# A change to a kernel

A Trainium2 kernel in raw Bass. Each change is traced through the code before it is run; then its result is given, and at the end why.

## The inputs

From the reference program:

~~~python
D_MODEL = 1024
BATCH = 1
SEQ = 512
DEPTH = 2
HEAD_DIM = 64
SB_HEADS = 4
MLA_HEADS = 4
RWKV_HEADS = 8
SB_WIDTH = SB_HEADS * HEAD_DIM
MLA_WIDTH = MLA_HEADS * HEAD_DIM
RWKV_WIDTH = RWKV_HEADS * HEAD_DIM
MIX_WIDTH = SB_WIDTH + MLA_WIDTH + RWKV_WIDTH
MLA_Q_LORA = 192
MLA_KV_LORA = 128
MLA_NOPE_DIM = 64
MLA_ROPE_DIM = 32
MLA_V_DIM = HEAD_DIM
ROPE_THETA = 10000.0
RWKV_DECAY_LORA = 64
RWKV_AAA_LORA = 64
RWKV_GATE_LORA = 128
RWKV_GN_EPS = 64e-5
SB_COLS = 3 * SB_WIDTH
MLA_COLS = MLA_Q_LORA + MLA_KV_LORA + MLA_ROPE_DIM
RWKV_COLS = 3 * RWKV_WIDTH + RWKV_DECAY_LORA + RWKV_AAA_LORA + RWKV_GATE_LORA
IN_COLS = SB_COLS + MLA_COLS + RWKV_COLS
D_FF = 2816
CONV_WIDTH = 3
Q_BLOCK = 128
LN_EPS = 1e-5
RMS_EPS = 1e-6
DEEPNORM_ALPHA = (2 * DEPTH) ** 0.25
DEEPNORM_BETA = (8 * DEPTH) ** -0.25
N_MIXERS = 2
N_LAYERS_A = (DEPTH + N_MIXERS - 1) // N_MIXERS
N_LAYERS_B = DEPTH // N_MIXERS
LRU_WIDTH = D_MODEL
LRU_HEADS = 4
CONV_WIDTH_2 = 4
LRU_C = 8.0
def setup_inputs(seed=0):
    out = dict(first_inputs(seed))
    for name, value in second_inputs(seed + 1).items():
        if name != "x":
            out[name + "_2"] = value
    return out
def setup_inputs(seed=0):
    import zlib
    import numpy as np
    out = dict(_drawn_inputs(seed))
    spreads = {}
    factors = {'mla_q_norm': 8.0,
     'mla_kv_norm': 8.0,
     'rwkv_w2': 8.0,
     'rwkv_a0': 7.211,
     'rwkv_k_k': 5.611,
     'rwkv_k_a': 4.78,
     'rwkv_gn_g': 8.0,
     'rwkv_gn_b': 8.0,
     'ffn_conv_b': 8.0,
     'norm_mix_g_2': 3.414,
     'lru_b_y_2': 8.0,
     'lru_b_in_2': 5.911,
     'lru_conv_b_2': 5.516,
     'lru_b_a_2': 8.0,
     'lru_b_x_2': 8.0,
     'lru_b_out_2': 22.199,
     'norm_ffn_g_2': 3.641,
     'pool_scale_2': 4.137}
    for name, (base, spread) in spreads.items():
        noise = np.random.default_rng([zlib.crc32(name.encode()), seed]).standard_normal(out[name].shape)
        drawn = base * np.exp(spread * noise) if base else spread * noise
        out[name] = __import__('jax').numpy.asarray(drawn.astype(out[name].dtype))
    for name, factor in factors.items():
        out[name] = (out[name] * factor).astype(out[name].dtype)
    return out
~~~

## The kernel

This version passes the check below. Parts that the changes do not touch are left out, as marked.

~~~python
from contextlib import ExitStack, contextmanager
import numpy as np
import concourse.bass as bass
from concourse import mybir
F32 = mybir.dt.float32
F32R = mybir.dt.float32r
I32 = mybir.dt.int32
ALU = mybir.AluOpType
ACT = mybir.ActivationFunctionType
AX_X = mybir.AxisListType.X
P = 128
S = 512
D = 1024
KT = D // P
CHUNK = KT * P
BLOCKS = S // P
DEPTH = 2
HD = 64
# ... lines 19 to 28 left out
C_MLA, C_SB, C_WAG = 0, 3, 9
C_UP, C_LORA = 11, 14
C_KRV = (13,) + tuple(range(15, 26))
C_WO = 26
C_FFN = []
# ... lines 34 to 37 left out
LC = _s
# ... lines 39 to 45 left out
XH2, XL2 = 32, 23
def uses_before(s, parity, special, both=()):
    return sum(1 for c in range(s) if c in both or (c % 2 == parity and c not in special))
BOTH1 = tuple(range(C_WO, C_WO + KT))
USES1 = [uses_before(LC, p, SPECIAL1, BOTH1) for p in range(2)]
class Place:
# ... lines 52 to 59 left out
    def bank(self, s, parity):
# ... lines 61 to 73 left out
    at, out = 0, {}
# ... lines 75 to 79 left out
V2, NV2 = columns(VECS2)
# ... lines 81 to 83 left out
VC, NVC = columns(CONSTS)
def constants():
# ... lines 86 to 102 left out
    inv = 1.0 / (np.float32(10000.0) ** (np.arange(0, 32, 2, dtype=np.float32) / np.float32(32)))
# ... lines 104 to 111 left out
def pool_bands():
# ... lines 113 to 116 left out
        for count in (np.full_like(t, win), np.minimum(t + 1, win)):
            out.append(np.where(inside, np.float32(1) / count.astype(np.float32), 0.0) - (t == s))
# ... lines 119 to 125 stand in the diff
    return k - (k > 7)
class Chain:
# ... lines 128 to 132 left out
        wait = self.apart or type(self.eng).wait_ge
# ... lines 134 to 142 left out
def build(nc, x_in, stream, mod_stream, vecs1, vecs2, consts, bands, c_rows, out):
    ctx = ExitStack()
    with ctx:
# ... lines 146 to 148 left out
        def at(name, shape, offset, dt=F32):
# ... lines 150 to 157 left out
        xh_at = top[0]
        xh = sb("xh", [P, KT, S], F32R)
        xl_at = top[0]
        xl = sb("xl", [P, KT, S], F32R)
# ... lines 162 to 164 left out
        cst = sb("cst", [P, NVC])
# ... lines 166 to 168 left out
        pv2 = sb("pv2", [P, NV2])
        cond = sb("cond", [P, D])
        mod = sb("mod", [P, DEPTH, 48])
        small = sb("small", [P, 16, 8])
# ... lines 173 to 180 left out
        norm_sum = at("norm_sum", [P, S], krv_at)
        norm_sq = at("norm_sq", [P, S], krv_at + 2048)
        sq = at("sq", [P, 2, S], krv_at + 4096)
        nt = at("nt", [P, 2, S], krv_at + 12288)
# ... lines 185 to 250 left out
        inv = at("inv", [P, 32, 32], at0)
# ... lines 252 to 275 left out
        shift_h = rg("shift_h", [P, 8], F32R)
        shift_l = rg("shift_l", [P, 8], F32R)
# ... lines 278 to 285 left out
        aux = [ctx.enter_context(nc.psum_tensor(f"aux{i}", [P, S], F32)) for i in range(6)]
        def sem(name):
            return ctx.enter_context(nc.semaphore(name))
        def const(name, rows=slice(0, P), n=None, off=0):
            n = n if n is not None else dict(CONSTS)[name]
            return cst[rows, VC[name] + off:VC[name] + off + n]
        def vec(name, t, rows=slice(0, P)):
            return pv[rows, bass.ds(V1[name] + t, 1)]
        def vec2(name, t):
            return pv2[:, bass.ds(V2[name] + t, 1)]
# ... lines 296 to 305 left out
        bank_free = [sem("bank0_read"), sem("bank1_read")]
        mod_landed = [sem("mod_landed0"), sem("mod_landed1")]
        mod_done, mod_out = sem("mod_done"), sem("mod_out")
        cond_sig, cond_ready = sem("cond_sig"), sem("cond_ready")
        xh_ready, xl_ready = sem("xh_ready"), sem("xl_ready")
        dve_chain, act_chain, pool_chain = sem("dve_chain"), sem("act_chain"), sem("pool_chain")
        sq_ready, sums_tile, sums_pe = sem("sq_ready"), sem("sums_tile"), sem("sums_pe")
        var_ready, sd_ready, stat_ready, rows_pe = (sem("var_ready"), sem("sd_ready"),
                                                    sem("stat_ready"), sem("rows_pe"))
        mean_ready, mean_pe, centred_x = sem("mean_ready"), sem("mean_pe"), sem("centred_x")
        n_mul, n_aff, xl_pool = sem("n_mul"), sem("n_aff"), sem("xl_pool")
# ... lines 317 to 347 left out
        wo_pe, sq_added = sem("wo_pe"), sem("sq_added")
# ... lines 349 to 354 left out
        lam_a, fold_ready = sem("lam_a"), sem("fold_ready")
        xc_ready, ax_read, a_ready = sem("xc_ready"), sem("ax_read"), sem("a_ready")
# ... lines 357 to 360 left out
        band_landed, shift_hi, shift_ready = (sem("band_landed"), sem("shift_hi"),
                                              sem("shift_ready"))
        zshift_pe, zshift_ready = sem("zshift_pe"), sem("zshift_ready")
        z_pe, z_out, pool_pe, sq_pe = sem("z_pe"), sem("z_out"), sem("pool_pe"), sem("sq_pe")
        out_tile, out_done = sem("out_tile"), sem("out_done")
# ... lines 366 to 375 left out
        LORA_BANKS = (aux[4], aux[5], aux[2], aux[3])
# ... lines 377 to 396 left out
        def wait_apart(eng, sem, value):
            eng.wait_ge(sem, value)
            eng.nop(nofuse=True)
        block = ctx.enter_context(nc.Block())
        @block.sync
        def _(sp):
# ... lines 403 to 421 left out
            first = C_FFN[0][0]
            with sp.Fori(0, DEPTH) as layer:
                n0 = layer * LC + 2
# ... lines 425 to 450 left out
        def _(pe):
# ... lines 452 to 487 left out
            def shared_low(tile_at, pool_at):
                def wait(k):
                    if k in POOL_LOW:
                        pe.wait_ge(xl_pool, pool_at + POOL_LOW.index(k) + 1)
                    else:
                        before = sum(1 for t in POOL_LOW if t < k)
                        pe.wait_ge(xl_ready, tile_at + k - before + 1)
                return wait
            def paired(pl, s, q, tile, order, h=xh, l=xl):
                done = []
                for k in order:
                    tile(k)
                    done.append(k)
                    for j in range(2):
                        if len(done) == 1 and len(order) == KT:
                            pe.wait_ge(lo_done, pl.chunk(s + j) + 1)
                            pe.wait_ge(bank_free[j], pl.use(s + j))
                        m = triple(s + j, k, h, l)
                        if len(done) == len(order):
                            m.then_inc(pe_chunk, 1)
                        elif len(order) == KT and k < 4 and set(range(4)) <= set(done):
                            m.then_inc(pe_half, 1)
                for j in range(2):
                    pe.wait_ge(lo_half, 2 * q + j + 1)
                    pe.wait_ge(bank_free[j], pl.use(s + j, 1))
                    for k in range(KT):
                        if k == 4:
                            pe.wait_ge(lo_done, pl.chunk(s + j, 1) + 1)
                        m = triple(s + j, k, h, l)
                    m.then_inc(pe_chunk, 1)
# ... lines 518 to 522 left out
            def section(pl, s, count, h, l, tiles=KT, tile_sem=None, tile_at=0):
                for j in range(2):
                    dense(pl, s + j, 0, h, l, tiles, tile_sem if j == 0 else None, tile_at)
                if count > 2:
# ... lines 527 to 535 stand in the diff
            def rows(bank, n):
                for t in range(BLOCKS):
                    m = pe.matmul(bank[:, t * P:(t + 1) * P],
                                  stat[:, n, t:t + 1].to_broadcast([P, P]),
                                  const("ident"), start=True, stop=True)
# ... lines 541 to 551 stand in the diff
                for n, _, last in parts:
                    if n == 0:
                        pe.wait_ge(bank_free[1], tail)
                    else:
                        pe.wait_ge(sq_ready, 8 * k + 8)
                    m = add(n, last, False, True)
                m.then_inc(sums_pe, 1)
                if k == 6:
                    return
                if centred:
                    pe.wait_ge(mean_ready, k + 1)
                    rows(aux[5], 0).then_inc(mean_pe, 1)
                pe.wait_ge(stat_ready, k + 1)
                rows(aux[4], 2).then_inc(rows_pe, 1)
# ... lines 566 to 758 left out
            def inverses(L):
                def product(n, b):
# ... lines 761 to 763 left out
                    for p in range(4):
                        for e in range(2):
                            for c in range(2):
                                r, h = HALVES[c], 2 * p + e
                                first = slice(HD * c, HD * c + 32)
# ... lines 769 to 887 left out
            def group_var(L, b):
                pe.wait_ge(u_read1, L * 4 + min(b + 3, 3) + 1)
                pe.wait_ge(ysq_ready, L * 4 + b + 1)
                pe.matmul(aux[1][:], const("heads"), ysq[:, b % 2, :], start=True,
                          stop=True).then_inc(gv_pe, 1)
            for L in range(DEPTH):
                pl = place1(L)
# ... lines 895 to 901 stand in the diff
                value_tokens(L, pl)
                dense(pl, C_WAG + 1, 0, xh, xl)
                latent_up(L, pl)
                dense(pl, C_KRV[0], 0, xh, xl)
# ... lines 906 to 913 left out
                for e in range(2):
                    pe.wait_ge(bank_free[e], pl.bank(C_WO + 2, e))
# ... lines 916 to 930 left out
                norm_sums(L * 2, pl.bank(C_WO + 8, 1))
                for g, tiles in enumerate(GROUPS1):
# ... lines 933 to 939 stand in the diff
                            tile_at=L * 22 + 8 * g)
                norm_sums(L * 2 + 1, pl.use(C_FFN[2][1] + 7) + 1)
            pl = PLACE2
            H0 = DEPTH * 22
            norm_sums(4)
            arriving(pl, C_IN, 4, KT, in_turn(xl_ready, XL2))
# ... lines 946 to 1057 left out
        def _(act):
            chain = Chain(act, act_chain)
            def prepare(pl, s, i=0, lead=False):
                slot = s % 2
                act.wait_ge(w_landed[slot], pl.landed(s, i))
                if not lead:
                    act.wait_ge(pe_chunk, pl.chunk(s, i) - 1)
                act.activation(wh[:, slot].rearrange("p k m -> p (k m)"), raw[:, slot, :],
                               ACT.Copy).then_inc(hi_done, 1)
            def done(pl, s, i=0, more=True):
                if more:
                    prepare(pl, s + 2, i)
                else:
                    act.wait_ge(pe_chunk, pl.chunk(s, i) + 1)
            def early(pl, s, q):
                for j in range(2):
                    act.wait_ge(w_landed[j], pl.landed(s + j, 1))
                    act.wait_ge(pe_half, 2 * q + j + 1)
                    act.activation(wh[:, j, 0:4].rearrange("p k m -> p (k m)"),
                                   raw[:, j, 0:4 * P], ACT.Copy).then_inc(hi_half, 1)
            def rest(pl, s):
                slot = s % 2
                act.wait_ge(pe_chunk, pl.chunk(s) + 1)
                act.activation(wh[:, slot, 4:8].rearrange("p k m -> p (k m)"),
                               raw[:, slot, 4 * P:8 * P], ACT.Copy).then_inc(hi_done, 1)
            def square(k, m):
                if m == 1:
                    act.wait_ge(sums_pe, k)
                elif m and k in (0, 2):
                    act.wait_ge(sq_added, 3 * k + max(1, m - 2))
                else:
                    act.wait_ge(sums_tile, 7 * norms_summed(k) + max(m + 1, 2))
                act.activation(sq[:, m % 2, :], x[:, m, :], ACT.Square).then_inc(sq_ready, 1)
# ... lines 1091 to 1093 left out
            def norm_stats(k):
                act.wait_ge(var_ready, k + 1)
# ... lines 1096 to 1111 stand in the diff
                split_hi(xh[:, m, :], x[:, m, :])
                if m < 2:
                    prepare(place1(0), m, 0, True)
# ... lines 1115 to 1117 left out
            lam = pv2[:, V2["lam"]:V2["lam"] + 8]
            chain(act.activation(small[:, 0, :], lam, ACT.Abs))
            chain(act.activation(small[:, 0, :], small[:, 0, :], ACT.Exp, scale=-1.0))
            act.activation(small[:, 1, :], small[:, 0, :], ACT.Ln, bias=1.0).then_inc(lam_a, 1)
# ... lines 1122 to 1124 left out
            def projections(L, pl):
                act.wait_ge(vecs_ready, L + 1)
                early(pl, C_MLA, L * 2)
                for j in range(2):
                    rest(pl, C_MLA + j)
                    act.activation(cq[:, j, :], dbank[j][:], ACT.Copy).then_inc(bank_free[j], 1)
                done(pl, C_MLA + 2)
                act.activation(ckv[:], dbank[0][:], ACT.Copy).then_inc(bank_free[0], 1)
# ... lines 1133 to 1190 left out
                for n in range(12):
                    p, src = n % 4, LORA_BANKS[n % 4][:]
# ... lines 1193 to 1200 left out
                    else:
                        if p >= 2:
                            act.wait_ge(cum_ready, L * 4 + p - 1)
                        a = act.activation(decay[:, p % 2, :], src, ACT.Sigmoid,
                                           bias=vec("w0", p))
                    a.then_inc(lora_read, 1)
                done(pl, C_LORA)
            def attention(L, pl):
                def weights(u):
# ... lines 1210 to 1218 left out
                    else:
                        act.wait_ge(mx_ready, L * (NU // 2) + u - NU // 2 + 1)
                        act.activation(keep[:, b, 0:n], z[:, 0:n], ACT.Exp, scale=MLA_SCALE,
                                       bias=small[:, 2, b:b + 1],
# ... lines 1223 to 1276 left out
            def prepare_chunks(L):
                base, i = L * 36, 0
                for upper, lower, mid in ((mtU, bl[:, 1], 0), (nT, lkT, 1)):
                    for b in range(BLOCKS):
                        for e in range(2):
                            act.wait_ge(prep_pe, base + i + 1)
                            src = pairs(aux[i % 6][:])
# ... lines 1284 to 1293 left out
            def scan_chunks(L):
                act.wait_ge(inv_turned, L * 2 + 1)
                halves = XT[:].rearrange("q p (n t) -> q (p n) t", t=HD)
                act.activation(halves[:, :, 0:32], xT32[:], ACT.Copy,
                               scale=const("upper_half")).then_inc(xt_ready, 1)
                act.activation(halves[:, :, 32:64], xT32[:], ACT.Copy,
                               scale=const("lower_half")).then_inc(xt_ready, 1)
# ... lines 1301 to 1356 left out
            def hidden_hi(ready, value, slot_i, j):
                act.wait_ge(ready, value)
                act.activation(hidh[:, slot_i, :], hf[:, j, :], ACT.Copy).then_inc(hidh_ready, 1)
            for L in range(DEPTH):
# ... lines 1361 to 1364 left out
                for m in range(4):
                    mix_part(L, m)
# ... lines 1367 to 1377 stand in the diff
                        t = L * 22 + 8 * g + i
                        if g == i == 0:
# ... lines 1380 to 1382 left out
                        else:
                            done(pl, up, i)
# ... lines 1385 to 1396 left out
                        act.activation(gel[:], cv[:], ACT.Gelu, bias=vec("conv_b", 8 * g + i))\
                           .then_inc(gel_ready, 1)
                    hidden_hi(bank_free[1], pl.use(up + 1, tiles - 1) + 1, tiles - 1, 0)
                    for i in range(KT // 2):
                        for j in range(2):
# ... lines 1402 to 1424 stand in the diff
                act.wait_ge(ua_zero, DEPTH + 1)
                act.activation(ua[:, 3:S + 3], dbank[j][:], ACT.Identity,
                               bias=vec2("b_in", m)).then_inc(bank_free[j], 1)
                act.wait_ge(xc_ready, m + 1)
                act.activation(hidh[:, m, :], xc[:, m, :], ACT.Copy).then_inc(hidh_ready, 1)
# ... lines 1430 to 1437 left out
            def gates(h):
                for o in range(4):
# ... lines 1440 to 1444 left out
                    act.activation(to[m], aux[(4 * h + o) % 6][:], ACT.Sigmoid,
                                   bias=vec2(("b_a", "b_x")[o // 2], m)).then_inc(ax_read, 1)
# ... lines 1447 to 1464 left out
            def gelu(m):
                i, j = m // 2, m % 2
                if m < 4:
                    act.wait_ge(bank_free[j], pl.use(C_Y + j, i) + 1)
                    act.activation(gate[:, m, :], gate[:, m, :], ACT.Gelu_apprx_tanh,
                                   bias=vec2("b_y", m)).then_inc(gate_ready, 1)
                else:
                    act.activation(gate[:, m, :], dbank[j][:], ACT.Gelu_apprx_tanh,
                                   bias=vec2("b_y", m)).then_inc(bank_free[j], 1)
# ... lines 1474 to 1504 left out
            gated_hi_2(7)
# ... lines 1506 to 1515 stand in the diff
                    m = i * 2 + j
                    gated_add(C_OUT + j, i, m, j, lambda m: mod[:, 0, bass.ds(16 + m, 1)],
                              lambda m: small[:, 8, bass.ds(m, 1)], 5)
# ... lines 1519 to 1526 stand in the diff
                        act.wait_ge(hf_ready, t)
# ... lines 1528 to 1530 left out
                    if first:
# ... lines 1532 to 1539 left out
                    def down(i, more):
                        for j in range(2):
# ... lines 1542 to 1547 left out
                            if ahead:
                                act.activation(xh[:, m, :], x[:, m, :], ACT.Copy,
                                               scale=small[:, 9, m:m + 1]).then_inc(xh_ready, 1)
# ... lines 1551 to 1562 left out
            def pool_shift(c):
                act.wait_ge(zshift_pe, c + 1)
                act.activation(z_shift[:, 2 * c:2 * c + 2, :].rearrange("p g o -> p (g o)"),
                               aux[5][:], ACT.Copy).then_inc(zshift_ready, 1)
            def pool_square(m):
# ... lines 1568 to 1570 left out
                act.activation(sq[:, m % 2, :], x[:, m, :], ACT.Square).then_inc(sq_ready, 1)
            pool_shift(0)
            norm_stats(6)
            done(pl, C_POOL)
            pool_shift(1)
            done(pl, C_POOL + 1)
            for m in range(KT):
# ... lines 1578 to 1587 stand in the diff
            tt, stt, ts = dve.tensor_tensor, dve.scalar_tensor_tensor, dve.tensor_scalar
            MUL, ADD, SUB = ALU.mult, ALU.add, ALU.subtract
            def prepare(n, slot):
                dve.wait_ge(hi_done, n + 1)
                tt(wl[:, slot].rearrange("p k m -> p (k m)"), raw[:, slot, :],
                   wh[:, slot].rearrange("p k m -> p (k m)").bitcast(F32), SUB)\
                    .then_inc(lo_done, 1)
            def done(pl, s, i=0, more=True):
                n = pl.chunk(s, i)
                if more:
                    prepare(n + 2, s % 2)
                dve.wait_ge(pe_chunk, n + 1)
# ... lines 1600 to 1611 left out
            def refill(pl, s, i=0, more=True):
                if more:
                    prepare(pl.chunk(s, i) + 2, s % 2)
            def low(dst, src, hi, ready):
                tt(dst, src, hi.bitcast(F32), SUB).then_inc(ready, 1)
            def norm_scale(k, centred, eps):
                dve.wait_ge(sums_pe, k + 1)
                mean, ex2, var, inv = stat[:, 0, 0:4], stat[:, 0, 4:8], stat[:, 1, 0:4], \
                    stat[:, 2, 0:4]
                if centred:
                    ts(stat[:, 0, :], aux[4][:, 0:8], 1.0 / D, None, MUL).then_inc(mean_ready, 1)
                    dve.wait_ge(mean_ready, k + 1)
                    chain(stt(var, mean, -1.0, mean, MUL, MUL))
# ... lines 1625 to 1640 stand in the diff
                dve.wait_ge(rows_pe, k + 1)
                def scale(m):
# ... lines 1643 to 1649 stand in the diff
                        centre(k, m + lead)
                    if m + 1 < KT:
# ... lines 1652 to 1668 stand in the diff
                if m < 2:
                    prepare(m, m)
            dve.wait_ge(in_landed, 32)
            dve.wait_ge(cond_sig, 1)
            tt(cond[:], cond[:], sig_c[:], MUL).then_inc(cond_ready, 1)
# ... lines 1674 to 1833 left out
            def diagonals(L):
                view = mtU[:].rearrange("q p (b n t) -> q p b n t", b=BLOCKS, n=2)
                dst = diag[:].rearrange("q t (p b n) -> q p b n t", p=4, b=BLOCKS)
# ... lines 1837 to 1866 left out
            def scan_chunks(L):
                k0 = L * 4
                halves = XT[:].rearrange("q p (b n t) -> q p b n t", b=BLOCKS, n=2)
                for b in range(BLOCKS):
                    dve.wait_ge(q_pe, k0 + b + 1)
                    dve.wait_ge(xt_ready, L * 2 + 2)
                    dst = halves[:, :, b, :, 32:64]
# ... lines 1874 to 1910 left out
                for b in range(BLOCKS):
# ... lines 1912 to 1916 left out
                    for c in range(2):
                        dve.wait_ge(gz_pe, k * 2 + c + 1)
                        src = pairs(aux[2 + c][:])
# ... lines 1920 to 1948 left out
            def residual(pl, s, i, m, alpha):
                dve.wait_ge(pe_chunk, pl.chunk(s, i) + 1)
                if alpha:
                    stt(x[:, m, :], x[:, m, :], ALPHA, dbank[s % 2][:], MUL, ADD)\
                        .then_inc(bank_free[s % 2], 1)
# ... lines 1954 to 1959 stand in the diff
                attention(L, pl)
                diagonals(L)
                inverses(L)
                for a in range(2):
                    refill(pl, C_WO + a)
                scan_chunks(L)
                for a in range(2, 4):
                    refill(pl, C_WO + a)
                for a in range(4):
                    for e in range(2):
                        if e == 0:
                            dve.wait_ge(wo_pe, L * 8 + 4 + a + 1)
                        else:
# ... lines 1973 to 1979 stand in the diff
                            if m > 2:
# ... lines 1981 to 1988 stand in the diff
                        if g == 2:
                            return
                        m = g * MODS + off + 2 * i + j
                        dve.wait_ge(mod_landed[j], (L * MODS + m // 2 + 1) * 16)
                        dve.tensor_tensor_reduce(mraw[:, j, :], mraw[:, j, :], cond[:], 1.0, 0.0,
                                                 MUL, ADD, mod_col[:, m:m + 1])\
# ... lines 1995 to 1998 left out
                    for i in range(tiles):
# ... lines 2000 to 2020 left out
                        tt(hf[:, 0, :], gel[:], dbank[1][:], MUL).then_inc(bank_free[1], 1)
                        mod_product(0, i, 1)
                    hidden_lo(tiles - 1)
                    for i in range(4):
                        for j in range(2):
                            residual(pl, down + j, i, i * 2 + j, g == 0)
                            refill(pl, down + j, i)
                            mod_product(16, i, j)
# ... lines 2029 to 2054 stand in the diff
                dve.wait_ge(bank_free[j], pl.use(C_IN + j, i) + 1)
                chain(ts(xc[:, m, :], ua[:, 3:S + 3], vec2("conv3", m), vec2("conv_b", m),
                         MUL, ADD))
                chain(stt(xc[:, m, :], ua[:, 2:S + 2], vec2("conv2", m), xc[:, m, :], MUL, ADD))
                chain(stt(xc[:, m, :], ua[:, 1:S + 1], vec2("conv1", m), xc[:, m, :], MUL, ADD))
                stt(xc[:, m, :], ua[:, 0:S], vec2("conv0", m), xc[:, m, :], MUL, ADD)\
                    .then_inc(xc_ready, 1)
# ... lines 2062 to 2129 left out
            for i in range(4):
                for j in range(2):
# ... lines 2132 to 2135 left out
                    tt(x[:, m, :], x[:, m, :], nt[:, j, :], ADD).then_inc(y_add, 1)
                    if i:
# ... lines 2138 to 2144 stand in the diff
                        dve.wait_ge(bank_free[j], pg.use(c0 + j, i) + 1)
                        tt(hf[:, j, :], gel[:], gel[:], MUL).then_inc(hf_ready, 1)
                        dve.wait_ge(hidh_ready, t + hidh0 + 1)
                        low(hidl[:, i * 2 + j, :], hf[:, j, :], hidh[:, i * 2 + j, :],
                            hidl_ready)
                    if first:
# ... lines 2151 to 2158 left out
                    def down(i, more):
                        for j in range(2):
                            m = i * 2 + j
                            dve.wait_ge(pe_chunk, pg.chunk(c0 + 8 + j, i) + 1)
                            stt(x[:, m, :], dbank[j][:], mod[:, lay, bass.ds(40 + m, 1)],
                                x[:, m, :], MUL, ADD).then_inc(bank_free[j], 1)
# ... lines 2165 to 2194 left out
            def token_scale(g):
                dve.wait_ge(zshift_ready, g // 2 + 1)
                for b in range(BLOCKS):
# ... lines 2198 to 2203 left out
                    stt(z_tok[:, g, b, :], ZBANKS[g][b // 2][:, 256 * (b % 2):256 * (b % 2) + 256],
                        stat[:, 2, b:b + 1], z_shift[:, g, :], MUL, ADD).then_inc(z_out, 1)
# ... lines 2206 to 2209 left out
            dve.wait_ge(stat_ready, 7)
# ... lines 2211 to 2215 left out
            refill(pl, C_POOL + 1)
            for m in range(KT):
                pool_add(m)
            ffn2(C_F1, 7, 7, 1, 24, 32, H0 + 16, True)
# ... lines 2220 to 2228 stand in the diff
            for n, s in enumerate((mod_done, mod_done, sums_tile, sums_tile)):
                pool.memset(small[:, 14, n:n + 1], 0.0).then_inc(s, 1)
            pool.wait_ge(in_landed, 32)
            def clear_sums(k, ready, value, centred=False):
                pool.wait_ge(sums_pe, k)
                wait_apart(pool, ready, value)
                if k in (0, 2):
                    chain(pool.memset(norm_sum[:], 0.0))
                    return
# ... lines 2238 to 2246 stand in the diff
                for m in range(KT - 1):
                    pool.wait_ge(sq_ready, 8 * s + m + 1)
                    pool.wait_ge(sums_tile, 7 * norms_summed(s) + m + 2)
                    if s in (0, 2):
                        pool.tensor_tensor(norm_sum[:], norm_sum[:], x[:, m, :], ALU.add)\
                            .then_inc(sums_tile, 1)
                        continue
                    if centred:
                        pool.tensor_tensor(norm_sum[:], norm_sum[:], x[:, m, :], ALU.add)
                    pool.tensor_tensor(norm_sq[:], norm_sq[:], sq[:, m % 2, :], ALU.add)\
                        .then_inc(sums_tile, 1)
            for L in range(DEPTH):
                pool.wait_ge(vecs_landed, 16 * (L + 1))
                wait_apart(pool, n_aff, L * 16)
                chain(pool.tensor_copy(pv[:], pv_next[:]))
                pool.tensor_scalar(one_minus[:, 0:14], pv[:, V1["mu"]:V1["mu"] + 14], -1.0, 1.0,
                                   ALU.mult, ALU.add)
                pool.tensor_scalar(one_minus[:, 14:18], pv[:, V1["k_a"]:V1["k_a"] + 4], -1.0, 1.0,
                                   ALU.mult, ALU.add).then_inc(vecs_ready, 1)
# ... lines 2266 to 2306 left out
                def masked(t, b, name, ready):
                    v = t[:, :, block_at(b)].rearrange("q p (n t) -> q p n t", n=2)
                    pool.tensor_tensor(v, v, mask(name), ALU.mult).then_inc(ready, 1)
# ... lines 2310 to 2314 left out
                    masked(bl[:, 1], b, "tri_incl", lb_masked)
                    masked(lkT, b, "tri_incl", lk_masked)
# ... lines 2317 to 2329 stand in the diff
                    for m in (2 * h, 2 * h + 1):
                        pool.tensor_tensor(gx[m], gx[m], xc[:, m, :], ALU.mult)\
                            .then_inc(gx_ready, 1)
            pool.wait_ge(n_aff, 32)
# ... lines 2334 to 2340 stand in the diff
    r = np.zeros((n, a.shape[1]), np.float32)
    part = a[k0:k0 + n]
    r[:part.shape[0]] = part
    return r
# ... lines 2345 to 2415 left out
    at = 0
# ... lines 2417 to 2464 left out
~~~

## The check

Each version is built for the chip and then run in the instruction-level simulator with its race detector on. The run must end, and the outputs must be finite and agree with the reference within bounds. A version can fail by a data race, a semaphore race, a deadlock, NaN or inf, wrong values, a read of memory that it has not written, or a refusal by the build. The simulator fills memory that was never written with NaN and refuses most reads of bytes that still belong to an earlier tile.

## Change 1, to the kernel above

~~~diff
--- before.py
+++ after.py
@@ -119,7 +119,6 @@
     return np.stack(out, 1).astype(np.float32)
 LN_EXP = "natural_log_exp_and_others"
 POOL_LOW = (1, 3, 5)
-LN_ORDER = (0, 2, 1, 4, 3, 6, 5, 7)
 def norms_scaled(k):
     return k - (k > 6)
 def norms_summed(k):
@@ -527,9 +526,9 @@
                     with pe.Fori(1, count // 2) as i:
                         for j in range(2):
                             dense(pl, s + j, i, h, l, tiles)
-            def add(n, src, first, last):
+            def add(n, src, first, last, bank=aux[4]):
                 for t in range(BLOCKS):
-                    m = pe.matmul(aux[4][:, 4 * n + t:4 * n + t + 1],
+                    m = pe.matmul(bank[:, 4 * n + t:4 * n + t + 1],
                                   src[:, t * P:(t + 1) * P], const("ones", n=1),
                                   start=first and t == 0, stop=last, skip_group_check=True)
                 return m
@@ -541,11 +540,37 @@
                 return m
             def norm_sums(k, tail=None, spare=2):
                 centred = tail is not None
+                if k == 4:
+                    for m in range(KT):
+                        pe.wait_ge(sq_ready, 8 * k + m + 1)
+                        add(1, sq[:, m % 2, :], m == 0, m == KT - 1, aux[3])\
+                            .then_inc(sums_tile if m < KT - 1 else sums_pe, 1)
+                    pe.wait_ge(n_mul, 8 * k)
+                    pe.wait_ge(stat_ready, k + 1)
+                    rows(aux[4], 2).then_inc(rows_pe, 1)
+                    for _ in range(spare):
+                        pe.matmul(aux[0][:], const("ident"), cst[:, 0:S], start=True, stop=True)
+                    return
+                if k in (0, 2):
+                    pe.wait_ge(n_mul, 8 * k)
+                    pe.wait_ge(bank_free[1], tail)
+                    add(0, x[:, KT - 1, :], True, False)
+                    pe.wait_ge(sums_tile, 7 * k + 9)
+                    add(0, norm_sum[:], False, True)
+                    pe.wait_ge(sq_added, 3 * k + 6)
+                    add(1, norm_sq[:], False, False)
+                    pe.wait_ge(sq_ready, 8 * k + 8)
+                    add(1, sq[:, 1, :], False, True).then_inc(sums_pe, 1)
+                    pe.wait_ge(mean_ready, k + 1)
+                    rows(aux[5], 0).then_inc(mean_pe, 1)
+                    pe.wait_ge(stat_ready, k + 1)
+                    rows(aux[4], 2).then_inc(rows_pe, 1)
+                    for _ in range(spare):
+                        pe.matmul(aux[0][:], const("ident"), cst[:, 0:S], start=True, stop=True)
+                    return
                 parts = ((0, norm_sum[:], x[:, KT - 1, :]),
                          (1, norm_sq[:], sq[:, 1, :]))[0 if centred else 1:]
                 pe.wait_ge(sums_tile, 7 * norms_summed(k) + 9)
-                if k in (0, 2):
-                    pe.wait_ge(sq_added, 3 * k + 6)
                 pe.wait_ge(n_mul, 8 * norms_scaled(k))
                 for n, most, _ in parts:
                     add(n, most, n == parts[0][0], False)
@@ -895,7 +920,7 @@
                 if L == 0:
                     paired(pl, C_MLA, L * 2, in_turn(xl_ready, 0), range(KT))
                 else:
-                    paired(pl, C_MLA, L * 2, shared_low(13, 3), LN_ORDER)
+                    paired(pl, C_MLA, L * 2, shared_low(13, 3), range(KT))
                 latent_sums(L)
                 for s in range(C_SB + 1, C_WAG + 1):
                     dense(pl, s, 0, xh, xl)
@@ -933,7 +958,7 @@
                     up, down = C_FFN[g]
                     if g == 0:
                         arriving(pl, up, L * 2 + 1, 2 * tiles,
-                                 shared_low(8 + L * 10, L * 6), LN_ORDER)
+                                 shared_low(8 + L * 10, L * 6), range(KT))
                     else:
                         section(pl, up, 2 * tiles, xh, xl)
                     section(pl, down, KT, hidh, hidl, tiles, tile_sem=hidl_ready,
@@ -1096,16 +1121,17 @@
                 act.activation(stat[:, 2, 0:4], stat[:, 2, 0:4], ACT.Sqrt).then_inc(sd_ready, 1)
             def split_hi(dst, src):
                 act.activation(dst, src, ACT.Copy).then_inc(xh_ready, 1)
-            def layer_norm(k, g, b, then=None):
+            def layer_norm(k, b, then=None):
                 norm_stats(k)
                 for m in range(KT):
                     act.wait_ge(n_mul, 8 * k + m + 1)
+                    if then is None:
+                        act.activation(xh[:, m, :], nt[:, m % 2, :], ACT.Identity,
+                                       bias=vec(b, m)).then_inc(xh_ready, 1)
                     act.activation(x[:, m, :], nt[:, m % 2, :], ACT.Identity,
-                                   scale=vec(g, m), bias=vec(b, m)).then_inc(n_aff, 1)
-                    act.wait_ge(n_aff, 8 * k + m + 1)
-                    if then is None:
-                        split_hi(xh[:, m, :], x[:, m, :])
-                    else:
+                                   bias=vec(b, m)).then_inc(n_aff, 1)
+                    if then is not None:
+                        act.wait_ge(n_aff, 8 * k + m + 1)
                         square(then, m)
             for m in range(KT):
                 act.wait_ge(x_landed[m // 2], 16)
@@ -1367,11 +1393,12 @@
                 scan_chunks(L)
                 for a in range(4):
                     for e in range(2):
-                        if e:
+                        if e and a < 3:
                             done(pl, C_WO + 4 + a)
                         act.wait_ge(bank_free[e], pl.bank(C_WO + 5 + a, e))
                         square(L * 2, 2 * a + e)
-                layer_norm(L * 2, "ln1_g", "ln1_b")
+                done(pl, C_WO + 7)
+                layer_norm(L * 2, "ln1_b")
                 for g, tiles in enumerate(GROUPS1):
                     up, down = C_FFN[g]
                     for i in range(tiles):
@@ -1402,23 +1429,21 @@
                             done(pl, down + j, i)
                             if g == 2:
                                 squares(pl, L * 2 + 1, down + j, i * 2 + j, i)
-                layer_norm(L * 2 + 1, "ln2_g", "ln2_b", 4 if L == DEPTH - 1 else None)
+                if L == DEPTH - 1:
+                    act.wait_ge(mod_out, DEPTH)
+                    act.activation(shift_h[:], mod[:, 1, 0:8], ACT.Copy).then_inc(shift_hi, 1)
+                layer_norm(L * 2 + 1, "ln2_b", 4 if L == DEPTH - 1 else None)
             pl = PLACE2
             H0 = DEPTH * 22
-            act.wait_ge(n_aff, 32)
-            act.wait_ge(mod_out, DEPTH)
-            act.activation(shift_h[:], mod[:, 1, 0:8], ACT.Copy).then_inc(shift_hi, 1)
-            def modulated(k, scale, bias):
-                act.wait_ge(fold_ready, 1)
+            def modulated(k, bias):
                 norm_stats(k)
                 n0 = 8 * norms_scaled(k)
                 for m in range(KT):
                     act.wait_ge(n_mul, n0 + m + 1)
-                    act.activation(nt[:, m % 2, :], nt[:, m % 2, :], ACT.Identity,
-                                   scale=scale(m), bias=bias(m)).then_inc(n_aff, 1)
-                    act.wait_ge(n_aff, n0 + m + 1)
-                    split_hi(xh[:, m, :], nt[:, m % 2, :])
-            modulated(4, lambda m: small[:, 4, m:m + 1], lambda m: mod[:, 0, m:m + 1])
+                    act.activation(xh[:, m, :], nt[:, m % 2, :], ACT.Identity,
+                                   bias=bias(m)).then_inc(xh_ready, 1)
+            act.wait_ge(fold_ready, 1)
+            modulated(4, lambda m: mod[:, 0, m:m + 1])
             def conv_input(i, j):
                 m = i * 2 + j
                 act.wait_ge(xc_ready, m)
@@ -1506,10 +1531,14 @@
             def gated_add(s, i, m, j, scale, bias, k):
                 if i == 0:
                     rest(pl, s)
+                elif i < 3:
+                    done(pl, s, i)
                 else:
-                    done(pl, s, i)
+                    done(pl, s, i, False)
                 act.activation(nt[:, j, :], dbank[j][:], ACT.Identity, scale=scale(m),
                                bias=bias(m)).then_inc(bank_free[j], 1)
+                if i == 3:
+                    prepare(pl, s + 2, i)
             early(pl, C_OUT, 5)
             for i in range(4):
                 for j in range(2):
@@ -1519,8 +1548,7 @@
                     act.wait_ge(y_add, m + 1)
                     square(5, m)
             def ffn2(c0, q, k, lay, hid0, last):
-                modulated(k, lambda m: small[:, 5 if lay == 0 else 10, m:m + 1],
-                          lambda m: mod[:, lay, 24 + m:25 + m])
+                modulated(k, lambda m: mod[:, lay, 24 + m:25 + m])
                 def group(pg, h0, first, stats, end):
                     def up(i, j):
                         t = h0 + i * 2 + j
@@ -1578,10 +1606,6 @@
                 pool_square(m)
             ffn2(C_F1, 7, 7, 1, 32, True)
             norm_stats(8)
-            for m in range(KT):
-                act.wait_ge(n_mul, 8 * norms_scaled(8) + m + 1)
-                act.activation(x[:, m, :], nt[:, m % 2, :], ACT.Copy,
-                               scale=vec2("final_g", m)).then_inc(out_tile, 1)
         @block.vector
         def _(dve):
             chain = Chain(dve, dve_chain)
@@ -1625,16 +1649,20 @@
                     chain(tt(var, var, ex2, ADD))
                     ts(inv, var, 0.0, eps, ALU.max, ADD).then_inc(var_ready, 1)
                 else:
-                    ts(inv, aux[4][:, 4:8], 1.0 / D, eps, MUL, ADD).then_inc(var_ready, 1)
+                    ts(inv, aux[3 if k == 4 else 4][:, 4:8], 1.0 / D, eps, MUL, ADD)\
+                        .then_inc(var_ready, 1)
                 dve.wait_ge(sd_ready, k + 1)
                 dve.reciprocal(inv, inv).then_inc(stat_ready, 1)
             def centre(k, m):
                 if m == 0:
                     dve.wait_ge(mean_pe, k + 1)
                 tt(x[:, m, :], x[:, m, :], aux[5][:], SUB).then_inc(centred_x, 1)
-            def normal(m):
-                tt(nt[:, m % 2, :], x[:, m, :], aux[4][:], MUL).then_inc(n_mul, 1)
-            def centred_tiles(k, xh_at):
+            def normal(m, gain):
+                stt(nt[:, m % 2, :], x[:, m, :], gain, aux[4][:], MUL, MUL).then_inc(n_mul, 1)
+            def shifted_low(m, shift):
+                stt(xl[:, m, :], nt[:, m % 2, :], shift, xh[:, m, :].bitcast(F32), ADD, SUB)\
+                    .then_inc(xl_ready, 1)
+            def centred_tiles(k, g, b, xh_at, xl_at):
                 lead = 3
                 for m in range(lead):
                     centre(k, m)
@@ -1643,7 +1671,10 @@
                     dve.wait_ge(centred_x, 8 * k + m + 1)
                     if m >= 2:
                         dve.wait_ge(n_aff, 8 * k + m - 1)
-                    normal(m)
+                        if xh_at is not None:
+                            dve.wait_ge(xl_ready, xl_at + m - 1
+                                        - sum(1 for t in POOL_LOW if t < m - 1))
+                    normal(m, vec(g, m))
                 scale(0)
                 for m in range(KT):
                     if m + lead < KT:
@@ -1652,17 +1683,17 @@
                         scale(m + 1)
                     if xh_at is not None and m not in POOL_LOW:
                         dve.wait_ge(xh_ready, xh_at + m + 1)
-                        low(xl[:, m, :], x[:, m, :], xh[:, m, :], xl_ready)
-            def norm_tiles(k, xh_at, xl_at):
+                        shifted_low(m, vec(b, m))
+            def norm_tiles(k, gain, shift, xh_at, xl_at):
                 dve.wait_ge(rows_pe, norms_scaled(k) + 1)
-                normal(0)
+                normal(0, gain(0))
                 for m in range(KT):
                     if m + 1 < KT:
                         if m:
                             dve.wait_ge(xl_ready, xl_at + m)
-                        normal(m + 1)
+                        normal(m + 1, gain(m + 1))
                     dve.wait_ge(xh_ready, xh_at + m + 1)
-                    low(xl[:, m, :], nt[:, m % 2, :], xh[:, m, :], xl_ready)
+                    shifted_low(m, shift(m))
             for m in range(KT):
                 dve.wait_ge(xh_ready, m + 1)
                 low(xl[:, m, :], x[:, m, :], xh[:, m, :], xl_ready)
@@ -1954,6 +1985,21 @@
                 else:
                     tt(x[:, m, :], x[:, m, :], dbank[s % 2][:], ADD)\
                         .then_inc(bank_free[s % 2], 1)
+            def folds():
+                dve.wait_ge(mod_out, DEPTH)
+                def fold(dst, l, at, gain):
+                    return stt(small[:, dst, :], mod[:, l, at:at + 8], 1.0, gain, ADD, MUL)
+                def gain(name, l):
+                    return pv2[:, V2[name] + 8 * l:V2[name] + 8 * l + 8]
+                fold(4, 0, 8, gain("mix_g", 0))
+                fold(5, 0, 32, gain("ffn_g", 0))
+                fold(9, 1, 8, gain("mix_g", 1))
+                fold(10, 1, 32, gain("ffn_g", 1))
+                dve.wait_ge(shift_hi, 1)
+                tt(shift_l[:], mod[:, 1, 0:8], shift_h[:].bitcast(F32), SUB).then_inc(shift_ready, 1)
+                tt(small[:, 8, :], mod[:, 0, 16:24], gain("b_out", 0), MUL)
+                tt(small[:, 11, :], mod[:, 1, 16:24], gain("pool_scale", 0), MUL)\
+                    .then_inc(fold_ready, 1)
             for L in range(DEPTH):
                 pl = place1(L)
                 projections(L, pl)
@@ -1973,7 +2019,7 @@
                             dve.wait_ge(pe_chunk, pl.chunk(C_WO + 4 + a) + 1)
                         m = 2 * a + e
                         tt(x[:, m, :], x[:, m, :], dbank[e][:], ADD).then_inc(bank_free[e], 1)
-                        if e:
+                        if e and a < 3:
                             refill(pl, C_WO + 4 + a)
                         if m >= 2:
                             dve.wait_ge(sq_ready, 16 * L + m)
@@ -1981,8 +2027,9 @@
                                 dve.wait_ge(sq_added, 6 * L + m - 2)
                             tt(norm_sq[:], sq[:, 0, :] if m == 2 else norm_sq[:],
                                sq[:, (m - 1) % 2, :], ADD).then_inc(sq_added, 1)
+                refill(pl, C_WO + 7)
                 norm_scale(L * 2, True, LN_EPS)
-                centred_tiles(L * 2, L * 16 + 8)
+                centred_tiles(L * 2, "ln1_g", "ln1_b", L * 16 + 8, L * 10 + 8)
                 for g, tiles in enumerate(GROUPS1):
                     up, down = C_FFN[g]
                     def mod_product(off, i, j):
@@ -2029,26 +2076,14 @@
                 dve.wait_ge(mod_done, (L + 1) * 2 * MODS + 2)
                 tt(mod[:, bass.ds(L, 1), :].rearrange("p l c -> p (l c)"), mod_col[:],
                    pv2[:, bass.ds(V2["b_mod"] + L * 48, 48)], ADD).then_inc(mod_out, 1)
+                if L == DEPTH - 1:
+                    folds()
                 norm_scale(L * 2 + 1, True, LN_EPS)
-                centred_tiles(L * 2 + 1, 16 if L == 0 else None)
+                centred_tiles(L * 2 + 1, "ln2_g", "ln2_b", 16 if L == 0 else None, 13)
             pl = PLACE2
             H0 = DEPTH * 22
-            dve.wait_ge(mod_out, DEPTH)
-            def fold(dst, l, at, gain):
-                return stt(small[:, dst, :], mod[:, l, at:at + 8], 1.0, gain, ADD, MUL)
-            def gain(name, l):
-                return pv2[:, V2[name] + 8 * l:V2[name] + 8 * l + 8]
-            fold(4, 0, 8, gain("mix_g", 0))
-            fold(5, 0, 32, gain("ffn_g", 0))
-            fold(9, 1, 8, gain("mix_g", 1))
-            fold(10, 1, 32, gain("ffn_g", 1))
-            dve.wait_ge(shift_hi, 1)
-            tt(shift_l[:], mod[:, 1, 0:8], shift_h[:].bitcast(F32), SUB).then_inc(shift_ready, 1)
-            tt(small[:, 8, :], mod[:, 0, 16:24], gain("b_out", 0), MUL)
-            tt(small[:, 11, :], mod[:, 1, 16:24], gain("pool_scale", 0), MUL)\
-                .then_inc(fold_ready, 1)
             norm_scale(4, False, RMS_EPS)
-            norm_tiles(4, XH2, XL2)
+            norm_tiles(4, lambda m: small[:, 4, m:m + 1], lambda m: mod[:, 0, m:m + 1], XH2, XL2)
             early(4)
             def conv(i, j):
                 m = i * 2 + j
@@ -2138,7 +2173,8 @@
                         refill(pl, C_OUT + j, i)
             def ffn2(c0, q, k, lay, tiles_at, hid0, hidh0, last):
                 norm_scale(k, False, RMS_EPS)
-                norm_tiles(k, XH2 + tiles_at, XL2 + tiles_at)
+                norm_tiles(k, lambda m: small[:, 5 if lay == 0 else 10, m:m + 1],
+                           lambda m: mod[:, lay, 24 + m:25 + m], XH2 + tiles_at, XL2 + tiles_at)
                 def group(pg, h0, first, end, ahead=False):
                     def up(i, j):
                         t = h0 + i * 2 + j
@@ -2220,9 +2256,8 @@
             norm_scale(8, False, RMS_EPS)
             dve.wait_ge(rows_pe, norms_scaled(8) + 1)
             for m in range(KT):
-                if m >= 2:
-                    dve.wait_ge(out_tile, m - 1)
-                normal(m)
+                stt(x[:, m, :], x[:, m, :], vec2("final_g", m), aux[4][:], MUL, MUL)\
+                    .then_inc(out_tile, 1)
         @block.gpsimd
         def _(pool):
             chain = Chain(pool, pool_chain, wait_apart)
@@ -2238,9 +2273,9 @@
                 if centred:
                     pool.memset(norm_sum[:], 0.0)
                 chain(pool.memset(norm_sq[:], 0.0))
-            def low_parts(xh_at):
+            def low_parts(x_at):
                 for m in POOL_LOW:
-                    pool.wait_ge(xh_ready, xh_at + m + 1)
+                    pool.wait_ge(n_aff, x_at + m + 1)
                     pool.tensor_tensor(xl[:, m, :], x[:, m, :], xh[:, m, :].bitcast(F32),
                                        ALU.subtract).then_inc(xl_pool, 1)
             def sum_tiles(s, centred=False):
@@ -2317,13 +2352,11 @@
                 clear_sums(L * 2, mixl_ready, L * 8 + 8, True)
                 pool.memset(ua[:, 0:3], 0.0).then_inc(ua_zero, 1)
                 sum_tiles(L * 2, True)
-                low_parts(L * 16 + 8)
+                low_parts(L * 16)
                 clear_sums(L * 2 + 1, n_aff, L * 16 + 8, True)
                 sum_tiles(L * 2 + 1, True)
                 if L == 0:
-                    low_parts(16)
-            clear_sums(4, sums_pe, 4)
-            sum_tiles(4)
+                    low_parts(8)
             def gated_inputs():
                 for h in range(4):
                     pool.wait_ge(ax_read, 4 * h + 4)
@@ -2334,7 +2367,7 @@
             pool.memset(ua[:, 0:3], 0.0).then_inc(ua_zero, 1)
             pool.wait_ge(xc_ready, 8)
             gated_inputs()
-            for k, ready, value in ((5, xc_ready, 8), (6, n_aff, 48), (8, n_aff, 56)):
+            for k, ready, value in ((5, xc_ready, 8), (6, xl_ready, XL2 + 16), (8, xl_ready, XL2 + 32)):
                 clear_sums(k, ready, value)
                 sum_tiles(k)
 def rows(a, k0, n=P):
~~~

### Trace

1. Hunks in order.
- `LN_ORDER` removed; `add` gains a `bank` operand.
- `norm_sums`: new branch for k=4 (sq tiles into aux[3], increments `sums_tile`/`sums_pe`) and for k in (0,2) (x[7] first, aux[4]).
- Both `LN_ORDER` uses become `range(KT)`.
- ACT `layer_norm`: xh straight from nt plus bias, x with bias only, gain gone.
- ACT wo loop: last `done` moved. `shift_h` moved ahead of the last norm. `modulated` writes xh only, with no `n_aff`. `gated_add` reorders its last prepare. Final ACT scaling removed.
- DVE `norm_scale` reads aux[3] for k=4. `normal` takes a gain. `shifted_low` computes nt + shift - xh. `centred_tiles` and `norm_tiles` take gains, shifts and an `xl_ready` base.
- DVE `folds` moved before norm 3. Last refill moved. Final tiles written in place in x.
- Pool: `low_parts` waits on `n_aff`; norm 4 sums removed; clears for k=6 and 8 wait on `xl_ready`.

2. `sums_tile` counts. It starts at 2 and gains 7 per norm, so norms 0 to 3 bring it to 30. In norm 4 PE adds seven, to 37. ACT `square(4, m)`: m=0 waits 30; m=1 waits `sums_pe` 4; m=2 waits 28+3=31, which is PE's read of tile 0; m=7 waits 36, the read of tile 5. The slots sq[m%2] are free in each case. Can Pool increment at the same time? `clear_sums(5, ...)` starts with `pool.wait_ge(sums_pe, k)` at 5, behind PE's last add, and `sum_tiles(5)` starts at 35+2=37. Closed.

3. PSUM for k=4. The first matmul has start at m=0, t=0, which clears the bank's bits; t=1..3 overwrite cleared columns and m=1..7 accumulate, as the Trainium skill's PSUM page describes. aux[4] is still read by norm 3's normals, but rows wait `n_mul` 32. DVE reads `aux[3][:, 4:8]` after `sums_pe` 5, and PE goes on only after `stat_ready` 5, so the later gate matmul into aux[3] is ordered. The last scan users of aux[3] sit in left-out lines, but they precede a whole FFN.

4. Norms 0 and 2. The x[7] product waits `bank_free[1]` at tail, the last residual add. Start clears aux[4], norm_sum accumulates, and columns 4 to 7 are first written with bits clear and then accumulated. `sq_added` 3k+6 and `sq_ready` 8k+8 stand before their operands. PE waits `sums_tile` 7k+9 before norm_sum. Closed.

5. nt reuse in `centred_tiles`. scale(2) waits `n_aff` 8k+1 and `xl_ready` xl_at+1-0, which is tile 0's low part. scale(4) waits xl_at+3-1=+2 (tiles 0, 2). scale(7) waits xl_at+6-3=+3 (tiles 0, 2, 4). Each needed low part was issued in an earlier iteration, so no cycle. Bases: 8 initial, then 5 per norm: 8, 13, 18, and XL2=23. They match `L * 10 + 8` and 13. shifted_low follows `xh_ready`, which follows `n_mul`, so its same-engine read of nt is ordered.

6. `low_parts`: x is written by the ACT instruction after the xh write. `n_aff` L*16+m+1 for ln1 and 8+m+1 for ln2 of layer 0 match 8k. ScalarE is strict FIFO per the Trainium skill's TensorE page. The producer of x is waited on directly, the xh write sits one instruction earlier in ACT's queue. No cycle there.

7. New reads of `pv`. `vec` returns a slice of `pv[rows, ...]`. Before, ln2 gain and bias were read only by ACT, whose affine carried `n_aff`. Now DVE reads `vec(g, m)` in `normal` and `vec(b, m)` in `shifted_low`. Who overwrites pv? Pool, at the top of each layer:
`wait_apart(pool, n_aff, L * 16)` then `chain(pool.tensor_copy(pv[:], pv_next[:]))`. For L=1 the threshold is 16.
Is DVE finished with layer 0's pv at 16?

8. Run norm k=1, last trips. DVE at m=6: `scale(7)` issues normal(7), `n_mul` reaches 16, then `shifted_low(6, vec(b, 6))`. DVE at m=7 waits `xh_ready` 24, then `shifted_low(7, vec(b, 7))` reads pv. ACT at m=7 waits `n_mul` 16, writes xh[7] and increments `xh_ready`, then writes x[7] and increments `n_aff` to 16 without waiting on DVE. So `n_aff` 16 orders normal(7)'s gain read before Pool's copy, but not shifted_low(7)'s bias read, nor, strictly, shifted_low(6)'s.

9. Does another Pool wait cover it? After `sum_tiles(1)` Pool runs `low_parts(8)`, whose last wait is `n_aff` 8+6=14, on ACT; then `vecs_landed` 32, a DMA landing of pv_next whose issuing lines are left out. pv_next is separate from pv, and nothing printed ties that DMA to `xl_ready`. No printed Pool wait names `xl_ready` before the norm-6 clear. The write of pv is therefore unordered with DVE's read of pv column ln2_b+7. In time both follow closely: the DVE low part and the ACT affine each start after xh[7].

10. Other places. `folds` precedes norm 3; ACT's `shift_h` waits `mod_out` 2, which DVE increments before folds, and folds wait `shift_hi` 1: no cycle. norm 4's nt[0] rewrite follows `sums_pe` 5, hence ACT's last affine. Clears for k=6 and 8 wait 23+16 and 23+32, matching tiles_at 8 and 24 plus eight. `gated_add` keeps its number of prepares. The in-place final x write follows `rows_pe`, with squares already read. pv2 is not rewritten by any printed line.

11. Weighing. The counts, PSUM groups and slot waits close. What remains is step 8: Pool's rewrite of pv for layer 1 is gated only by ACT's `n_aff`, while DVE has become a reader of ln2_b through `shifted_low(7)`. It holds on every schedule as a missing order, whether or not stale values result. The forecast is a data race on pv between Pool's copy and DVE's bias read. The residual doubt is the unseen line that issues the pv_next DMA.

Verdict before the run: it fails with a data race (chance of passing: 14 in 100).

### Result

The version failed with a data race.

~~~text
RaceCondition: Single-core race (core 0)
WRITE(pv_57) without proper synchronization with prior op READ(pv_57) which is DVE instruction #732, but this WRITE is only synchronized with DVE instructions through #731.
Prior Instruction I-13657 : DVE TensorScalarPtr wait:S[xh_ready]>=23 out=[dt.float32r@xl_51_set+3072:[[4096, 128], [1, 512]]] in=[dt.float32@nt_69_set:[[1024, 128], [1, 512]], dt.float32@pv_57_set+163:[[165, 128], [1, 1]], dt.float32@xh_50_set+3072:[[4096, 128], [1, 512]]] op0=AluOpType.add reverse0=False op1=AluOpType.subtract reverse1=False apply_transpose=False is_tensor_scalar_addr=False is_scalar_tensor_tensor=True is_tensor_tensor_scan=False negate_second_output=False  update:S[xl_ready]++1
Current Instruction I-16637 :  PL TensorCopy out=[dt.float32@pv_57_set:[[165, 128], [1, 165]]] in=[dt.float32@pv_next_56_set:[[165, 128], [1, 165]]]  update:S[pool_chain]++1
~~~

## Trying a fix

Step 8 found it. DVE #732, waiting `xh_ready` 23 and reading `pv` at 163, is `shifted_low(6, vec(b, 6))` of norm 1; #731 is `normal(7)`, the last that `n_aff` 16 covers. Pool needs `xl_ready` 8 + 5 + 5 = 18, which also covers tile 7.

~~~diff
--- before.py
+++ after.py
@@ -2293,4 +2293,6 @@
             for L in range(DEPTH):
                 pool.wait_ge(vecs_landed, 16 * (L + 1))
+                if L:
+                    pool.wait_ge(xl_ready, 18)
                 wait_apart(pool, n_aff, L * 16)
                 chain(pool.tensor_copy(pv[:], pv_next[:]))
~~~

The eighteenth `xl_ready` increment is `shifted_low(7)` of norm 1, so both bias reads precede the copy; `n_aff` 16 still covers ACT's reads. Those low parts need nothing that Pool does after the copy, so no cycle appears. Layer 0 gets no extra wait. Later increments follow the counted ones on DVE. The remaining risk is a second fault in layer 1 or the second model, behind left-out lines, that the first race hid. Chance of passing: 77 in 100.

The patched version passed the check.

The run confirms, for the simulator, that layer 0's last bias reads now come before Pool's refill of `pv`, and that no second fault shows; the patched version was not run on a chip. The patch cures the fault. It gives up only the overlap of that refill, and of the Pool work behind it, with the last two low parts of layer 0's second norm, and keeps the whole change. The printed code shows no other place to mend.

## Why change 1 failed

What protected these lines before the change is that DVE's low part did not touch `pv`: ACT read both ln2 vectors, in the affine that carries `n_aff`, the very semaphore on which Pool's refill waits.

The deciding rule comes from the message, and the Trainium skill's architecture overview agrees: engines run in parallel, and unsynchronised access to one memory is a real hazard. A chip could add layer 1's bias in place of layer 0's when it forms the low part; whether timing would ever lose the race is not run.

The trace in hindsight. The forecast was right, by the right cause. Steps 7 and 8 decided it, and both hold: the new DVE readers of `pv`, and a Pool wait that reaches DVE only through `normal(7)`. Step 8 put `shifted_low(7)` first and added `shifted_low(6)`; the message names the latter's read.

Step 3 rested on left-out lines for the earlier users of `aux[3]`, and step 9 left the `pv_next` DMA open. The pass of the patched version settles the first for the simulator, and the reported race settles the second. Step 9's "In time both follow closely" was an estimate that no run shows.

To carry over. When a scale or bias operand moves to another engine, find the instruction that refills its buffer and check that its wait counts the new reader's last read, not just the old reader's semaphore.
